# A change to a kernel

A Trainium2 kernel in Tile. Each change is traced through the code before it is run; then its result is given, and at the end why.

## The inputs

From the reference program:

~~~python
D_MODEL = 2048
BATCH = 1
SEQ = 256
DEPTH = 1
N_Q_HEADS = 32
N_KV_HEADS = 4
GROUP = N_Q_HEADS // N_KV_HEADS
HEAD_DIM = 64
ATTN_WIDTH = N_Q_HEADS * HEAD_DIM
KV_WIDTH = N_KV_HEADS * HEAD_DIM
WINDOW = 128
BLOCK = 128
NEG_INF = -1e30
N_BUCKETS = 32
MAX_DISTANCE = 128
LRU_WIDTH = D_MODEL
LRU_BLOCKS = 16
LRU_BLOCK_W = LRU_WIDTH // LRU_BLOCKS
CONV_WIDTH = 4
LRU_C = 8.0
D_FF = 4 * D_MODEL
EPS = 1e-6
IN_SPLITS = (LRU_WIDTH, LRU_WIDTH, ATTN_WIDTH, KV_WIDTH, KV_WIDTH, D_MODEL, D_MODEL)
IN_WIDTH = sum(IN_SPLITS)
kernel_name = "hybrid_rglru_swa_sink_sqrelu_adaln"
_drawn_inputs = setup_inputs
def setup_inputs(seed: int = 0) -> dict:
    key = jax.random.key(seed)
    ks = jax.random.split(key, 24)
    f32 = jnp.float32
    L, D = DEPTH, D_MODEL
    def nrm(k, shape, scale):
        return jax.random.normal(k, shape, f32) * scale
    a_c = jax.random.uniform(ks[12], (L, LRU_WIDTH), f32, 0.9, 0.999)
    a0 = a_c ** (1.0 / LRU_C)
    lam = jnp.log(a0) - jnp.log1p(-a0)
    return {
        "x": nrm(ks[0], (BATCH, SEQ, D), 1.0),
        "c": nrm(ks[1], (BATCH, D), 1.0),
        "w_ada": nrm(ks[2], (L, D, 6 * D), 0.5 * D ** -0.5),
        "b_ada": nrm(ks[3], (L, 6 * D), 0.02),
        "norm1_g": 1.0 + nrm(ks[4], (L, D), 0.02),
        "w_in": nrm(ks[5], (L, D, IN_WIDTH), D ** -0.5),
        "conv_w": nrm(ks[6], (L, CONV_WIDTH, LRU_WIDTH), CONV_WIDTH ** -0.5),
        "conv_b": nrm(ks[7], (L, LRU_WIDTH), 0.02),
        "lru_wa": nrm(ks[8], (L, LRU_BLOCKS, LRU_BLOCK_W, LRU_BLOCK_W), LRU_BLOCK_W ** -0.5),
        "lru_ba": nrm(ks[9], (L, LRU_WIDTH), 0.02),
        "lru_wx": nrm(ks[10], (L, LRU_BLOCKS, LRU_BLOCK_W, LRU_BLOCK_W), LRU_BLOCK_W ** -0.5),
        "lru_bx": nrm(ks[11], (L, LRU_WIDTH), 0.02),
        "lru_lambda": lam,
        "w_lru_out": nrm(ks[13], (L, LRU_WIDTH, D), LRU_WIDTH ** -0.5),
        "w_attn_out": nrm(ks[14], (L, ATTN_WIDTH, D), ATTN_WIDTH ** -0.5),
        "attn_sinks": nrm(ks[15], (L, N_Q_HEADS), 1.0),
        "rel_bias": nrm(ks[16], (N_BUCKETS, N_Q_HEADS), 0.5),
        "w_out": nrm(ks[17], (L, D, D), D ** -0.5),
        "norm2_g": 1.0 + nrm(ks[18], (L, D), 0.02),
        "w_ff1": nrm(ks[19], (L, D, D_FF), D ** -0.5),
        "w_ff2": nrm(ks[20], (L, D_FF, D), D_FF ** -0.5),
        "final_g": 1.0 + nrm(ks[21], (D,), 0.02),
    }
def setup_inputs(seed=0):
    import zlib
    import numpy as np
    out = dict(_drawn_inputs(seed))
    spreads = {}
    factors = {'norm1_g': 8.0,
     'conv_b': 5.788,
     'lru_wa': 2.769,
     'lru_ba': 44.347,
     'lru_bx': 8.0,
     'attn_sinks': 44.551,
     'rel_bias': 3.551,
     'norm2_g': 16.76,
     'final_g': 7.754}
    for name, (base, spread) in spreads.items():
        noise = np.random.default_rng([zlib.crc32(name.encode()), seed]).standard_normal(out[name].shape)
        drawn = base * np.exp(spread * noise) if base else spread * noise
        out[name] = __import__('jax').numpy.asarray(drawn.astype(out[name].dtype))
    for name, factor in factors.items():
        out[name] = (out[name] * factor).astype(out[name].dtype)
    return out
~~~

## The kernel

This version passes the check below.

~~~python
import math
from contextlib import ExitStack
import numpy as np
import concourse.bass as bass
import concourse.tile as tile
from concourse import mybir
from concourse._compat import with_exitstack
F32 = mybir.dt.float32
F32R = mybir.dt.float32r
AF = mybir.ActivationFunctionType
ALU = mybir.AluOpType
PSUM = bass.MemoryType.PSUM
DRAM = bass.MemoryType.DRAM
P = 128
T = 256
KT = 16
NH = 32
HD = 64
NEG = -1e30
EPS = 1e-6
F_K, F_V, F_Q, F_LX, F_LG, F_GA, F_GB = 0, 2, 4, 20, 36, 52, 68
W_IN_ORDER = (list(range(48, 50)) + list(range(50, 52)) + list(range(32, 48)) + list(range(0, 16))
              + list(range(16, 32)) + list(range(52, 68)) + list(range(68, 84)))
RAW_BUFS, WH_BUFS, WCH = 4, 3, 1024
LAG, CC, CG, CV, CS = 2, 1, .6, .3, 2.5
SSD = 4
LAG, CC, CG, CV, CS = 2, 1.0, 0.6, 0.3, 2.5
ADA_LAST, QUIET_OUT, QUIET_FF1 = 0.3, 2, 3
LOOK, CREDIT, Z_FROM, ADA_RATE, ADA_FIRST = 2, 2.3, 12, 0.45, 0.85
PASSES = [(0, 2, 56), (2, 6, 56), (6, 10, 40)]
NATIVE = {(2, u) for u in range(0, 56, 16)}
NATIVE_REST = set()
ADA_ORDER = ([j + KT * s for j in range(KT) for s in (0, 1)] + [KT * s + j for s in (2, 4, 3, 5) for j in range(KT)])
def _done(f):
    return max([k1 for k0, k1, n in PASSES if f < n], default=0)
V_BADA, V_G1, V_CW, V_CB, V_BA, V_BX, V_LAM, V_G2, V_GF, V_C, V_SINK = (
    0, 96, 112, 176, 192, 208, 224, 240, 256, 272, 288)
NV = 288 + 2 * NH
@with_exitstack
def hybrid_layer(ctx: ExitStack, tc: tile.TileContext, x, xt, wada, w_p, w_r, w_f, vec, lruw, relb,
                 onehot, maskc, ident, out):
    nc = tc.nc
    te, ve, se = nc.tensor, nc.vector, nc.scalar
    cp = ctx.enter_context(tc.tile_pool(name="cp", bufs=1))
    wp = ctx.enter_context(tc.tile_pool(name="wp", bufs=2))
    kp = ctx.enter_context(tc.tile_pool(name="kp", bufs=49))
    tp = ctx.enter_context(tc.tile_pool(name="tp", bufs=9))
    sp = ctx.enter_context(tc.tile_pool(name="sp", bufs=2))
    pg = ctx.enter_context(tc.tile_pool(name="pg", bufs=4, space=PSUM))
    pa = ctx.enter_context(tc.tile_pool(name="pa", bufs=4, space=PSUM))
    dp = ctx.enter_context(tc.tile_pool(name="dp", bufs=1, space=DRAM))
    cnt = [0]
    def nm(s):
        cnt[0] += 1
        return f"{s}{cnt[0]}"
    def pair(dt=F32):
        return kp.tile([P, 2, T], dt, tag="k2", name=nm("k"))
    def tmp(shape=(P, 2, T), dt=F32):
        return tp.tile(list(shape), dt, tag="t2", name=nm("t"))
    def bank(shape):
        return pa.tile(list(shape), F32, tag="pa", name=nm("pa"))
    vc = cp.tile([P, NV], F32, name="vc")
    nc.sync.dma_start(out=vc, in_=vec)
    idt = cp.tile([P, P], F32, name="idt")
    nc.sync.dma_start(out=idt, in_=ident)
    xtok = {}
    for b in range(2):
        for q in range(4):
            xtok[b, q] = kp.tile([P, 512], F32, tag="k2", name=nm("xt"))
            nc.sync.dma_start(out=xtok[b, q], in_=xt[b, :, q * 512:(q + 1) * 512])
    ones = cp.tile([P, P], F32, name="ones")
    ve.memset(ones, 1.0)
    eps = cp.tile([P, 1], F32, name="eps")
    ve.memset(eps, EPS)
    def rstd_cols(ss):
        st = sp.tile([P, 8], F32, tag="st", name=nm("st"), bufs=2)
        v, s, r, q = st[:, 0:2], st[:, 2:4], st[:, 4:6], st[:, 6:8]
        ve.tensor_scalar(out=v, in0=ss, scalar1=1.0 / 2048, scalar2=EPS, op0=ALU.mult, op1=ALU.add)
        se.activation(s, v, AF.Sqrt)
        ve.reciprocal(out=r, in_=s)
        ve.scalar_tensor_tensor(out=q, in0=r, scalar=-0.5, in1=r, op0=ALU.mult, op1=ALU.mult)
        ve.tensor_tensor(out=q, in0=q, in1=v, op=ALU.mult)
        ve.scalar_tensor_tensor(out=r, in0=q, scalar=1.5, in1=r, op0=ALU.add, op1=ALU.mult)
        return r
    def rstd_of(accsq):
        ps = bank([P, 2])
        for b in range(2):
            te.matmul(ps[:, b:b + 1], lhsT=accsq[:, b * P:(b + 1) * P], rhs=ones[:, 0:1], start=True, stop=True)
        r = rstd_cols(ps)
        dg = tmp([P, T])
        for b in range(2):
            ve.tensor_scalar(out=dg[:, b * P:(b + 1) * P], in0=idt, scalar1=r[:, b:b + 1], scalar2=None,
                             op0=ALU.mult)
        pr = bank([P, T])
        te.matmul(pr, lhsT=ones, rhs=dg, start=True, stop=True)
        rs = sp.tile([P, T], F32, tag="rs", name=nm("rs"), bufs=1)
        se.activation(rs, pr, AF.Copy)
        return rs
    def sumsq(asq, xt, first):
        if first:
            se.activation(asq, xt, AF.Square)
        else:
            q = tmp([P, T])
            se.activation(q, xt, AF.Square)
            ve.tensor_tensor(out=asq, in0=asq, in1=q, op=ALU.add)
    def split(src, bias=None):
        hl = pair(F32R)
        if bias is None:
            se.activation(hl[:, 0], src, AF.Copy)
            ve.tensor_tensor(out=hl[:, 1], in0=src, in1=hl[:, 0].bitcast(F32), op=ALU.subtract)
        else:
            se.activation(hl[:, 0], src, AF.Identity, bias=bias)
            ve.scalar_tensor_tensor(out=hl[:, 1], in0=src, scalar=bias, in1=hl[:, 0].bitcast(F32),
                                    op0=ALU.add, op1=ALU.subtract)
        return hl
    def w_dma(src, n):
        raw = wp.tile([P, 2048], F32, tag="raw", name=nm("rw"), bufs=RAW_BUFS)
        nc.sync.dma_start(out=raw[:, :n], in_=src)
        return raw, n
    def w_split(raw, n):
        parts = []
        for o in range(0, n, WCH):
            c = min(WCH, n - o)
            wh = wp.tile([P, WCH], F32R, tag="wh", name=nm("wh"), bufs=WH_BUFS)
            se.activation(wh[:, :c], raw[:, o:o + c], AF.Copy)
            wl = wp.tile([P, WCH], F32R, tag="wl", name=nm("wl"), bufs=WH_BUFS)
            ve.tensor_tensor(out=wl[:, :c], in0=raw[:, o:o + c], in1=wh[:, :c].bitcast(F32), op=ALU.subtract)
            parts.append((wh, wl))
        return parts
    def w_load(src, n):
        return w_split(*w_dma(src, n))
    def gemm(parts, o, acts):
        ps = pg.tile([P, T], F32, tag="pg", name=nm("pg"))
        n = len(acts)
        for k, hl in enumerate(acts):
            e = (o + k) * P
            wh, wl = parts[e // WCH]
            w = slice(e % WCH, e % WCH + P)
            te.matmul(ps, lhsT=wh[:, w], rhs=hl[:, 0], start=k == 0, stop=False)
            te.matmul(ps, lhsT=wh[:, w], rhs=hl[:, 1], start=False, stop=False)
            te.matmul(ps, lhsT=wl[:, w], rhs=hl[:, 0], start=False, stop=k == n - 1)
        return ps
    def gemm_native(raw, o, k0, k1):
        ps = pg.tile([P, T], F32, tag="pg", name=nm("pg"))
        for k in range(k0, k1):
            e = (o + k - k0) * P
            te.matmul(ps, lhsT=raw[:, e:e + P], rhs=xs[k // 2][:, k % 2], start=k == k0, stop=k == k1 - 1)
        return ps
    full = [0]
    sc = cp.tile([P, KT], F32, name="sc")
    tc.keep_in_program_order(se.activation(sc, vc[:, V_C:V_C + KT], AF.Sigmoid))
    ve.tensor_tensor(out=sc, in0=sc, in1=vc[:, V_C:V_C + KT], op=ALU.mult)
    tc.keep_in_program_order(se.activation(tmp([P, 1]), ones[:, 0:1], AF.Sqrt))
    scr = cp.tile([P, KT * P], F32, name="scr")
    for q in range(4):
        pc = bank([P, 512])
        dg = tmp([P, 512])
        ve.tensor_tensor(out=dg.rearrange("p (k f) -> p k f", k=4), in0=idt[:, None, :].broadcast_to((P, 4, P)),
                         in1=sc[:, 4 * q:4 * q + 4, None].broadcast_to((P, 4, P)), op=ALU.mult)
        te.matmul(pc, lhsT=ones, rhs=dg, start=True, stop=True)
        se.activation(scr[:, q * 512:(q + 1) * 512], pc, AF.Copy)
    ssq = sp.tile([P, 2, 4], F32, tag="ssq", name="ssq", bufs=1)
    ss1 = sp.tile([P, 2], F32, tag="ss1", name="ss1", bufs=1)
    for b in range(2):
        for q in range(4):
            xq = xtok[b, q]
            if b == 0:
                ve.tensor_tensor_reduce(out=tmp([P, 512]), in0=xq, in1=xq, scale=1.0, scalar=0.0, op0=ALU.mult,
                                        op1=ALU.add, accum_out=ssq[:, b, q:q + 1])
            else:
                se.activation(tmp([P, 512]), xq, AF.Square, accum_out=ssq[:, b, q:q + 1])
    ve.tensor_reduce(out=ss1, in_=ssq, axis=mybir.AxisListType.X, op=ALU.add)
    rs1 = rstd_cols(ss1)
    xs = []
    for q in range(4):
        for b in range(2):
            ve.tensor_scalar(out=xtok[b, q], in0=xtok[b, q], scalar1=rs1[:, b:b + 1], scalar2=None, op0=ALU.mult)
        for j in (2 * q, 2 * q + 1):
            px = bank([P, 512])
            for i in range(2):
                for b in range(2):
                    e = (2 * (j % 2) + i) * P
                    te.transpose(px[:, i * T + b * P:i * T + (b + 1) * P], xtok[b, q][:, e:e + P], idt)
            xs.append(pair())
            se.activation(xs[j].rearrange("p a b -> p (a b)"), px, AF.Copy)
    mod = cp.tile([P, 6 * KT], F32, name="mod")
    ada_next = [0]
    def ada_unit():
        n = ada_next[0]
        ada_next[0] += 1
        raw = wp.tile([P, KT * P], F32, tag="raw", name=nm("ra"), bufs=RAW_BUFS)
        nc.sync.dma_start(out=raw, in_=wada[n])
        c = ADA_ORDER[n]
        r = ve.tensor_tensor_reduce(out=raw, in0=raw, in1=scr, scale=1.0, scalar=vc[:, V_BADA + c:V_BADA + c + 1],
                                    op0=ALU.mult, op1=ALU.add, accum_out=mod[:, c:c + 1])
        if n in (0, 4):
            tc.keep_in_program_order(r)
        return n
    h = [None] * KT
    a1 = cp.tile([P, KT], F32, name="a1")
    def ada_norm1():
        n = ada_unit()
        if n % 2 == 1:
            j = n // 2
            xj = xs[j // 2][:, j % 2]
            ve.scalar_tensor_tensor(out=a1[:, j:j + 1], in0=mod[:, KT + j:KT + j + 1], scalar=1.0,
                                    in1=vc[:, V_G1 + j:V_G1 + j + 1], op0=ALU.add, op1=ALU.mult)
            se.activation(xj, xj, AF.Identity, scale=a1[:, j:j + 1], bias=mod[:, j:j + 1])
            h[j] = split(xj)
    for _ in range(2 * PASSES[0][1] - 2):
        ada_norm1()
    relt = cp.tile([32, NH], F32, name="relt")
    ud = dp.tile([32, 384], F32, name="ud")
    def rel_lines():
        ohc, mkc, ub = (tmp([32, 384]) for _ in range(3))
        for t, src in ((relt, relb), (ohc, onehot), (mkc, maskc)):
            tc.keep_in_program_order(se.dma_start(out=t, in_=src))
        pu = bank([32, 384])
        te.matmul(pu, lhsT=relt, rhs=ohc, start=True, stop=True)
        ve.tensor_tensor(out=ub, in0=pu, in1=mkc, op=ALU.add)
        se.dma_start(out=ud, in_=ub)
    sp4 = cp.tile([P, KT], F32, name="sp4")
    sp8 = cp.tile([P, KT], F32, name="sp8")
    def softplus():
        lam = vc[:, V_LAM:V_LAM + KT]
        t = tmp([P, 6, KT])
        e, s, d, s2, pl, z = (t[:, i] for i in range(6))
        tc.keep_in_program_order(se.activation(e, lam, AF.Abs))
        se.activation(e, e, AF.Exp, scale=-1.0)
        ve.tensor_scalar(out=d, in0=e, scalar1=2.0, scalar2=None, op0=ALU.add)
        ve.reciprocal(out=d, in_=d)
        ve.tensor_tensor(out=s, in0=e, in1=d, op=ALU.mult)
        ve.tensor_tensor(out=s2, in0=s, in1=s, op=ALU.mult)
        ve.tensor_scalar(out=pl, in0=s2, scalar1=1.0 / 15, scalar2=1.0 / 13, op0=ALU.mult, op1=ALU.add)
        for n in (11, 9, 7, 5, 3, 1):
            ve.tensor_tensor(out=pl, in0=pl, in1=s2, op=ALU.mult)
            ve.tensor_scalar(out=pl, in0=pl, scalar1=1.0 / n, scalar2=None, op0=ALU.add)
        ve.tensor_tensor(out=pl, in0=pl, in1=s, op=ALU.mult)
        ve.tensor_scalar(out=z, in0=lam, scalar1=-4.0, scalar2=0.0, op0=ALU.mult, op1=ALU.max)
        ve.scalar_tensor_tensor(out=sp4, in0=pl, scalar=8.0, in1=z, op0=ALU.mult, op1=ALU.add)
        ve.tensor_scalar(out=sp8, in0=sp4, scalar1=-2.0, scalar2=None, op0=ALU.mult)
    res = {}
    cur = [None]
    def add_part(ps, f):
        sc_q = F_Q <= f < F_LX
        if f not in res:
            if f % 2 == 0:
                cur[0] = pair()
            res[f] = cur[0][:, f % 2]
            se.activation(res[f], ps, AF.Copy, scale=0.125 if sc_q else 1.0)
        elif sc_q:
            ve.scalar_tensor_tensor(out=res[f], in0=ps, scalar=0.125, in1=res[f], op0=ALU.mult, op1=ALU.add)
        else:
            ve.tensor_tensor(out=res[f], in0=ps, in1=res[f], op=ALU.add)
    n_pass, ada_due = 0, 0.0
    for k0, k1, n in PASSES:
        kw = k1 - k0
        per = KT // kw
        for u in range(0, n, per):
            nf = min(per, n - u)
            raw = w_dma(w_p[n_pass, :, 0:nf * kw * P], nf * kw * P)
            n_pass += 1
            while h[k1 - 1] is None:
                ada_norm1()
            if (k0, u) in NATIVE:
                for i in range(nf):
                    add_part(gemm_native(raw[0], i * kw, k0, k1), u + i)
            else:
                wts = w_split(*raw)
                for i in range(nf):
                    add_part(gemm(wts, i * kw, h[k0:k1]), u + i)
            ada_due += ADA_FIRST
            while ada_due > 0 and ada_next[0] < 2 * KT:
                ada_norm1()
                ada_due -= 1
    rel_lines()
    softplus()
    while ada_next[0] < 2 * KT:
        ada_norm1()
    units, side = [], []
    w_off = [0]
    def add_unit(run, src=None, n=2048, native=False):
        if src is None:
            src = w_f[full[0]]
            full[0] += 1
        units.append((run, src, n, native))
    def later(cost, fn, *a):
        side.append((cost, fn, a))
    def in_unit(f, fin, nf=1):
        kd = _done(f)
        if kd:
            n = (KT - kd) * nf * P
            src = w_r[w_off[0]:w_off[0] + n * P].rearrange("(p n) -> p n", p=P)
            w_off[0] += n * P
            def run(w):
                for i in range(nf):
                    o = i * (KT - kd)
                    ps = gemm_native(w, o, kd, KT) if f in NATIVE_REST else gemm(w, o, h[kd:])
                    fin(f + i, ps, res[f + i])
            add_unit(run, src, n, f in NATIVE_REST)
        else:
            add_unit(lambda w: fin(f, gemm(w, 0, h), None))
    def in_units(f0, n, fin):
        f = f0
        while f < f0 + n:
            nf = 2 if f + 1 < f0 + n and _done(f) == _done(f + 1) and _done(f) >= KT // 2 else 1
            in_unit(f, lambda f, ps, part: fin(f - f0, ps, part), nf)
            f += nf
    kd = [cp.tile([P, T], F32, name=f"kd{i}") for i in range(4)]
    vtok = cp.tile([P, 2, T], F32, name="vtok")
    def k_fin(f, ps, part):
        for hf in range(2):
            src = slice(64 * hf, 64 * hf + 64)
            for o in range(2):
                ve.tensor_tensor(out=kd[2 * f + hf][64 * o:64 * o + 64, ::-1], in0=ps[src], in1=part[src],
                                 op=ALU.add)
    def v_fin(f, ps, part):
        vr = tmp([P, T])
        ve.tensor_tensor(out=vr[:, ::-1], in0=ps, in1=part, op=ALU.add)
        pt = bank([P, T])
        for b in range(2):
            te.transpose(pt[:, b * P:(b + 1) * P], vr[:, b * P:(b + 1) * P], idt)
        for b in range(2):
            se.activation(vtok[:, b, f * P:(f + 1) * P], pt[:, b * P:(b + 1) * P], AF.Copy)
    tab = {"name": None, "cur": [], "prev": []}
    def table(name, ins):
        if name != tab["name"]:
            tab["name"], tab["prev"], tab["cur"] = name, tab["cur"], []
        for p in tab["prev"]:
            tc.add_manual_dep(ins.ins, p.name,
                              mybir.DependencyInfo(mybir.DependencyClass.NoSync, mybir.DependencyReason.DATA),
                              reason="activation table")
        tab["cur"].append(ins.ins)
    HALVES = ((0, slice(0, 128)), (1, slice(128, 384)))
    ast = {}
    def att_scores(g):
        kv = g // 2
        bt = sp.tile([P, 4, T], F32, tag="bias", name=nm("bt"), bufs=1)
        se.dma_start(out=bt, in_=bass.AP(tensor=ud.tensor, offset=ud.offset + 4 * g * 384,
                                         ap=[[1, P], [384, 4], [1, T]]))
        st = sp.tile([P, 4, 8], F32, tag="ast", name=nm("as"), bufs=2)
        m, ng, dn, es = st[:, 0], st[:, 1], st[:, 2], st[:, 3]
        ss = []
        sink = vc[:, V_SINK + 8 * g:V_SINK + 8 * g + 8]
        for t in range(2):
            q = res[F_Q + 2 * g + t]
            pss = [bank([P, 384]) for _ in range(2)]
            for qs, ks, sl in ((slice(0, 128), slice(128, 256), slice(0, 128)),
                               (slice(128, 256), slice(0, 256), slice(128, 384))):
                for i in range(2):
                    hd = slice(64 * i, 64 * i + 64)
                    te.matmul(pss[i][:, sl], lhsT=q[hd, qs], rhs=kd[kv][hd, ks], start=True, stop=True)
            for i in range(2):
                s = tmp([P, 384])
                for b, sl in HALVES:
                    c = 2 * (2 * t + i) + b
                    ve.tensor_tensor_reduce(out=s[:, sl], in0=pss[i][:, sl], in1=bt[:, 2 * t + i, 0:128 * (b + 1)],
                                            scale=1.0, scalar=sink[:, c:c + 1], op0=ALU.add, op1=ALU.max,
                                            accum_out=m[:, c:c + 1])
                ss.append(s)
        ve.tensor_scalar(out=ng, in0=m, scalar1=-1.0, scalar2=None, op0=ALU.mult)
        ve.tensor_tensor(out=es, in0=sink, in1=m, op=ALU.subtract)
        table("exp", se.activation(es, es, AF.Exp))
        for i in range(4):
            for b, sl in HALVES:
                c = 2 * i + b
                table("exp", se.activation(ss[i][:, sl], ss[i][:, sl], AF.Exp, bias=ng[:, c:c + 1],
                                           accum_out=dn[:, c:c + 1]))
        ve.tensor_tensor(out=dn, in0=dn, in1=es, op=ALU.add)
        ve.reciprocal(out=dn, in_=dn)
        ast[g] = ss, dn
    def att_values(g):
        kv = g // 2
        ss, dn = ast.pop(g)
        vs = slice(64 * kv, 64 * kv + 64)
        for t in range(2):
            po = bank([P, T])
            pvs = []
            for i in (2 * t, 2 * t + 1):
                for b, sl in HALVES:
                    c = 2 * i + b
                    ve.tensor_scalar(out=ss[i][:, sl], in0=ss[i][:, sl], scalar1=dn[:, c:c + 1], scalar2=None,
                                     op0=ALU.mult)
                pt = bank([P, 384])
                for n, j in enumerate((0, 2, 1)):
                    te.transpose(pt[:, n * P:(n + 1) * P], ss[i][:, j * P:(j + 1) * P], idt)
                pv = tmp([P, 384])
                se.activation(pv, pt, AF.Copy)
                pvs.append(pv)
            for kb, cols, pc in ((1, slice(0, 256), slice(0, 256)), (0, slice(128, 256), slice(256, 384))):
                for i in range(2):
                    te.matmul(po[64 * i:64 * i + 64, cols], lhsT=vtok[:, kb, vs], rhs=pvs[i][:, pc],
                              start=kb == 1, stop=kb == 0)
            se.activation(res[F_Q + 2 * g + t], po, AF.Copy)
    def q_fin(f, ps, part):
        ve.scalar_tensor_tensor(out=part, in0=ps, scalar=0.125, in1=part, op0=ALU.mult, op1=ALU.add)
        if f % 2 == 1:
            later(CS, att_scores, f // 2)
            if f > 1:
                later(CV, att_values, f // 2 - 1)
            if f == 15:
                later(CV, att_values, 7)
    lw, ri, ys, cv = {}, {}, {}, {}
    def lru_conv(j):
        if j % 4 == 0:
            lw[0] = sp.tile([P, 4, 2, P], F32, tag="lruw", name=nm("lw"), bufs=1)
            tc.keep_in_program_order(nc.sync.dma_start(out=lw[0], in_=lruw[j // 4]))
        if j % 2 == 0:
            ys[0] = tmp()
        xj, y = res[F_LX + j], ys[0][:, j % 2]
        def cw(k):
            c = V_CW + k * KT + j
            return vc[:, c:c + 1]
        se.activation(y, xj, AF.Identity, scale=cw(3), bias=vc[:, V_CB + j:V_CB + j + 1])
        for d in (3, 2, 1):
            ve.scalar_tensor_tensor(out=y[:, d:], in0=xj[:, :T - d], scalar=cw(3 - d), in1=y[:, d:],
                                    op0=ALU.mult, op1=ALU.add)
        cv[j] = y
    def lru_gates(j):
        xj, y = res[F_LX + j], cv.pop(j)
        pr, pi = bank([P, T]), bank([P, T])
        te.matmul(pr, lhsT=lw[0][:, j % 4, 0], rhs=y, start=True, stop=True)
        te.matmul(pi, lhsT=lw[0][:, j % 4, 1], rhs=y, start=True, stop=True)
        t = ri[j] = tmp()
        r, i = t[:, 0], t[:, 1]
        table("sigmoid", se.activation(r, pr, AF.Sigmoid, bias=vc[:, V_BA + j:V_BA + j + 1]))
        table("sigmoid", se.activation(i, pi, AF.Sigmoid, bias=vc[:, V_BX + j:V_BX + j + 1]))
        ve.tensor_tensor(out=xj, in0=i, in1=y, op=ALU.mult)
    def lru_decay(j):
        r, a = ri[j][:, 0], ri[j][:, 1]
        table("exp", se.activation(a, r, AF.Exp, scale=sp8[:, j:j + 1]))
        table("exp", se.activation(r, r, AF.Tanh, scale=sp4[:, j:j + 1]))
        ve.scalar_tensor_tensor(out=r, in0=a, scalar=1.0, in1=r, op0=ALU.add, op1=ALU.mult)
        se.activation(a, r, AF.Identity, scale=-1.0, bias=ones[:, 0:1])
        ve.scalar_tensor_tensor(out=r, in0=r, scalar=2.0, in1=r, op0=ALU.subtract, op1=ALU.mult)
    def lru_scan(j):
        t = ri.pop(j)
        u = res[F_LX + j]
        table("sqrt", se.activation(t[:, 0], t[:, 0], AF.Sqrt, scale=-1.0))
        ve.tensor_tensor(out=u[:, 1:T], in0=u[:, 1:T], in1=t[:, 0, 1:T], op=ALU.mult)
        ve.tensor_tensor_scan(out=u, data0=t[:, 1], data1=u, initial=0.0, op0=ALU.mult, op1=ALU.add)
    def lx_fin(j, ps, part):
        ve.tensor_tensor(out=part, in0=ps, in1=part, op=ALU.add)
        if j % 4 == 3:
            for i in range(j - 3, j + 1 + LAG):
                if i <= j:
                    later(CC, lru_conv, i)
                if i - LAG >= j - 3:
                    later(CG, lru_gates, i - LAG)
            for i in range(j - 3, j + 1):
                later(0.8, lru_decay, i)
            for i in range(j - 3, j + 1):
                later(1.0, lru_scan, i)
    rec = {}
    c_gelu = math.sqrt(2.0 / math.pi)
    def lru_gelu(j):
        gt = res[F_LG + j]
        t = tmp()
        s, w = t[:, 0], t[:, 1]
        se.activation(s, gt, AF.Square, scale=math.sqrt(0.044715))
        ve.scalar_tensor_tensor(out=s, in0=s, scalar=1.0, in1=gt, op0=ALU.add, op1=ALU.mult)
        table("exp", se.activation(w, s, AF.Tanh, scale=c_gelu))
        ve.scalar_tensor_tensor(out=w, in0=w, scalar=1.0, in1=gt, op0=ALU.add, op1=ALU.mult)
        ve.scalar_tensor_tensor(out=res[F_LX + j], in0=w, scalar=0.5, in1=res[F_LX + j], op0=ALU.mult, op1=ALU.mult)
    def lg_fin(j, ps, part):
        ve.tensor_tensor(out=part, in0=ps, in1=part, op=ALU.add)
        later(1.6, lru_gelu, j)
    bg = [None]
    def branch_gate(f, ps, part):
        if part is None:
            if f % 2 == 0:
                bg[0] = pair()
            res[f] = bg[0][:, f % 2]
            se.activation(res[f], ps, AF.Tanh, scale=0.5)
        else:
            ve.tensor_tensor(out=part, in0=ps, in1=part, op=ALU.add)
            se.activation(part, part, AF.Tanh, scale=0.5)
    att, mg = {}, {}
    def split_att(f):
        att[f] = split(res[F_Q + f])
    def ya_unit(f):
        def run(w):
            if f == 0:
                for j in range(16):
                    rec[j] = split(res[F_LX + j])
            ps = gemm(w, 0, [rec[j] for j in range(16)])
            later(0.4, split_att, f)
            ta = res[F_GA + f]
            ve.scalar_tensor_tensor(out=ta, in0=ta, scalar=1.0, in1=ps, op0=ALU.add, op1=ALU.mult)
        add_unit(run)
    def yb_unit(f):
        def run(w):
            ps = gemm(w, 0, [att[j] for j in range(16)])
            ta, tb = res[F_GA + f], res[F_GB + f]
            ve.scalar_tensor_tensor(out=tb, in0=tb, scalar=1.0, in1=ps, op0=ALU.add, op1=ALU.mult)
            ve.tensor_tensor(out=ta, in0=ta, in1=tb, op=ALU.add)
            mg[f] = split(ta)
        add_unit(run)
    x1, x1p, z = {}, {}, {}
    g1h = cp.tile([P, KT], F32, name="g1h")
    a2 = cp.tile([P, KT], F32, name="a2")
    stat = {}
    def make_z(f):
        t = z[f] = kp.tile([P, 516], F32R, tag="k2", name=nm("z"))
        sh = mod[:, 3 * KT + f:3 * KT + f + 1]
        al = a2[:, f:f + 1]
        se.activation(t[:, 0:256], x1[f], AF.Copy, scale=al)
        ve.scalar_tensor_tensor(out=t[:, 258:514], in0=x1[f], scalar=al, in1=t[:, 0:256].bitcast(F32),
                                op0=ALU.mult, op1=ALU.subtract)
        ve.tensor_copy(t[:, 256:257], sh)
        ve.tensor_tensor(out=t[:, 257:258], in0=sh, in1=t[:, 256:257].bitcast(F32), op=ALU.subtract)
    def out_unit(f):
        def run(w):
            ps = gemm(w, 0, [mg[j] for j in range(16)])
            if f == 0:
                ve.tensor_scalar(out=g1h, in0=mod[:, 2 * KT:3 * KT], scalar1=0.5, scalar2=None, op0=ALU.mult)
                stat[2] = sp.tile([P, T], F32, tag="asq", name=nm("asq"), bufs=1)
            if f % 2 == 0:
                x1p[f // 2] = pair()
                nc.sync.dma_start(out=x1p[f // 2], in_=x[f // 2])
            o = x1[f] = x1p[f // 2][:, f % 2]
            ve.scalar_tensor_tensor(out=o, in0=ps, scalar=g1h[:, f:f + 1], in1=o, op0=ALU.mult, op1=ALU.add)
            sumsq(stat[2], o, f == 0)
            if f == Z_FROM:
                flush(5 * KT)
                ve.scalar_tensor_tensor(out=a2, in0=mod[:, 4 * KT:5 * KT], scalar=1.0, in1=vc[:, V_G2:V_G2 + KT],
                                        op0=ALU.add, op1=ALU.mult)
                for i in range(f):
                    later(0.5, make_z, i)
            if f >= Z_FROM:
                later(0.5, make_z, f)
            if f == 15:
                flush()
                stat[2] = rstd_of(stat[2])
        add_unit(run)
    ff = {}
    def ff1_unit(c, f):
        def run(w):
            ps = pg.tile([P, 258], F32, tag="pg", name=nm("pg"))
            for k in range(KT):
                wh, wl = w[k * P // WCH]
                e = slice(k * P % WCH, k * P % WCH + P)
                te.matmul(ps, lhsT=wh[:, e], rhs=z[k][:, 0:258], start=k == 0, stop=False)
                te.matmul(ps[:, 0:256], lhsT=wh[:, e], rhs=z[k][:, 258:514], start=False, stop=False)
                te.matmul(ps, lhsT=wl[:, e], rhs=z[k][:, 0:258], start=False, stop=k == KT - 1)
            sh = sp.tile([P, 1], F32, tag="sh", name=nm("sh"), bufs=3)
            ve.tensor_reduce(out=sh, in_=ps[:, 256:258], axis=mybir.AxisListType.X, op=ALU.add)
            t = tmp()
            ve.tensor_tensor(out=t[:, 0], in0=ps[:, 0:256], in1=stat[2], op=ALU.mult)
            se.activation(t[:, 0], t[:, 0], AF.Relu, bias=sh)
            se.activation(t[:, 1], t[:, 0], AF.Square)
            ff[c, f] = split(t[:, 1])
        add_unit(run)
    def ff2_unit(c, f):
        def run(w):
            if c == 0:
                flush(5 * KT + f + 1)
            ps = gemm(w, 0, [ff[c, j] for j in range(16)])
            ve.scalar_tensor_tensor(out=x1[f], in0=ps, scalar=mod[:, 5 * KT + f:5 * KT + f + 1], in1=x1[f],
                                    op0=ALU.mult, op1=ALU.add)
            if c == 3:
                if f == 0:
                    stat[3] = sp.tile([P, T], F32, tag="asq", name=nm("asq"), bufs=1)
                if f < 15:
                    sumsq(stat[3], x1[f], f == 0)
                else:
                    stat[4] = tmp([P, T])
                    se.activation(stat[4], x1[f], AF.Square)
                se.activation(x1[f], x1[f], AF.Copy, scale=vc[:, V_GF + f:V_GF + f + 1])
        add_unit(run)
    def flush(n_ada=0):
        while side:
            _, fn, a = side.pop(0)
            fn(*a)
        while ada_next[0] < n_ada:
            ada_unit()
    in_units(F_K, 2, k_fin)
    in_units(F_V, 2, v_fin)
    in_units(F_Q, 16, q_fin)
    in_units(F_LX, 16, lx_fin)
    in_units(F_LG, 16, lg_fin)
    in_units(F_GA, 16, lambda f, ps, part: branch_gate(F_GA + f, ps, part))
    in_units(F_GB, 16, lambda f, ps, part: branch_gate(F_GB + f, ps, part))
    n_ya = len(units)
    n_z = n_ya + 32 + Z_FROM
    n_ff1 = n_ya + 48
    for f in range(16):
        ya_unit(f)
    for f in range(16):
        yb_unit(f)
    for f in range(16):
        out_unit(f)
    for c in range(4):
        for f in range(16):
            ff1_unit(c, f)
        for f in range(16):
            ff2_unit(c, f)
    ready, credit, ada_credit = {}, 0.0, 0.0
    for n, (run, src, size, native) in enumerate(units):
        for j in range(n, min(n + LOOK + 1, len(units))):
            if j not in ready:
                ready[j] = w_dma(*units[j][1:3])[0] if units[j][3] else w_load(*units[j][1:3])
        if n == n_ya:
            flush()
        run(ready[n])
        ready[n] = None
        credit = min(credit + CREDIT * size / 2048, 6.0)
        while credit > 0 and side:
            cost, fn, a = side.pop(0)
            fn(*a)
            credit -= cost
        left = n_z - n
        if n < n_ya:
            ada_credit += size / 2048 * ADA_RATE
        else:
            ada_credit += max(0, 5 * KT - ada_next[0]) / left if left > 0 else ADA_LAST
        if n_ff1 - QUIET_OUT <= n < n_ff1 or n_ff1 + 16 - QUIET_FF1 <= n < n_ff1 + 16:
            continue
        while ada_credit > 0 and ada_next[0] < 6 * KT:
            ada_unit()
            ada_credit -= 1
    def turn(n):
        q, b = divmod(n, 2)
        pt = bank([P, 512]) if n % 2 else pg.tile([P, 512], F32, tag="pg", name=nm("pt"))
        for i in range(4):
            te.transpose(pt[:, i * P:(i + 1) * P], x1[4 * q + i][:, b * P:(b + 1) * P], idt)
        return pt
    turned = [turn(n) for n in range(2)]
    pq = bank([P, 2])
    for b in range(2):
        for n in (3, 4):
            te.matmul(pq[:, b:b + 1], lhsT=stat[n][:, b * P:(b + 1) * P], rhs=ones[:, 0:1], start=n == 3, stop=n == 4)
    rs3 = rstd_cols(pq)
    for n in range(8):
        q, b = divmod(n, 2)
        pt = turned[n] if n < 2 else turn(n)
        o = tmp([P, 512])
        ca = 256 if n == 0 else 512 if n % 2 else 0
        if ca > 0:
            se.activation(o[:, :ca], pt[:, :ca], AF.Copy, scale=rs3[:, b:b + 1])
        if ca < 512:
            ve.tensor_scalar(out=o[:, ca:], in0=pt[:, ca:], scalar1=rs3[:, b:b + 1], scalar2=None, op0=ALU.mult)
        nc.sync.dma_start(out=out[b, :, q * 512:(q + 1) * 512], in_=o)
def _buckets():
    rel = np.arange(128)
    big = 16 + (np.log(np.maximum(rel, 1).astype(np.float32) / np.float32(16)) / np.float32(math.log(8.0))
                * np.float32(16)).astype(np.int32)
    return np.where(rel < 16, rel, np.minimum(big, 31))
def _cols(v):
    return np.asarray(v).reshape(-1, P).T
def _tiles(w):
    k, f = w.shape
    return w.reshape(k // P, P, f // P, P).transpose(2, 1, 0, 3)
def _pack(i):
    a = {k: np.asarray(v) for k, v in i.items()}
    f32 = np.float32
    d = {}
    xt = a["x"][0].T.reshape(8, 2, P, T).transpose(0, 2, 1, 3)
    d["x"] = xt.reshape(8, P, 2, T)
    d["xt"] = a["x"][0].reshape(2, P, KT * P)
    d["wada"] = a["w_ada"][0].T.reshape(6 * KT, P, KT * P)[np.array(ADA_ORDER)]
    wi = _tiles(a["w_in"][0])[np.array(W_IN_ORDER)]
    units = []
    for k0, k1, n in PASSES:
        per = KT // (k1 - k0)
        for u in range(0, n, per):
            w = np.zeros((P, KT * P), f32)
            t = wi[u:min(u + per, n), :, k0:k1].transpose(1, 0, 2, 3).reshape(P, -1)
            w[:, :t.shape[1]] = t
            units.append(w)
    d["w_p"] = np.stack(units)
    na = max(n for _, _, n in PASSES)
    rest, f = [], 0
    for f0, n in ((F_K, 2), (F_V, 2), (F_Q, 16), (F_LX, 16), (F_LG, 16), (F_GA, 16)):
        f = f0
        while f < f0 + n and _done(f):
            nf = 2 if f + 1 < f0 + n and _done(f) == _done(f + 1) and _done(f) >= KT // 2 else 1
            rest.append(wi[f:f + nf, :, _done(f):].transpose(1, 0, 2, 3).reshape(-1))
            f += nf
    d["w_r"] = np.concatenate(rest)
    t1 = _tiles(a["w_ff1"][0])
    t2 = _tiles(a["w_ff2"][0])
    fl = [wi[na:], _tiles(a["w_lru_out"][0]), _tiles(a["w_attn_out"][0]), _tiles(a["w_out"][0])]
    for c in range(4):
        fl += [t1[16 * c:16 * c + 16], t2[:, :, 16 * c:16 * c + 16]]
    d["w_f"] = np.concatenate(fl).reshape(-1, P, 2048)
    vec = np.zeros((P, NV), f32)
    for o, v in ((V_BADA, a["b_ada"]), (V_G1, a["norm1_g"]), (V_CW, a["conv_w"]), (V_CB, a["conv_b"]),
                 (V_BA, a["lru_ba"]), (V_BX, a["lru_bx"]), (V_LAM, a["lru_lambda"]), (V_G2, a["norm2_g"]),
                 (V_GF, a["final_g"]), (V_C, a["c"])):
        cv = _cols(v)
        vec[:, o:o + cv.shape[1]] = cv
    vec[:, V_SINK:] = np.repeat(a["attn_sinks"].reshape(-1), 2)[None, :]
    d["vec"] = vec
    lw = np.stack([a["lru_wa"][0], a["lru_wx"][0]], axis=1)
    d["lruw"] = lw.reshape(4, 4, 2, P, P).transpose(0, 3, 1, 2, 4)
    d["relb"] = a["rel_bias"]
    oh = np.zeros((32, 384), f32)
    mk = np.full((32, 384), NEG, f32)
    b = _buckets()
    for m in range(127, 255):
        oh[b[m - 127], m] = 1.0
        mk[:, m] = 0.0
    d["onehot"], d["maskc"], d["ident"] = oh, mk, np.eye(P, dtype=f32)
    return {k: np.ascontiguousarray(v) for k, v in d.items()}
OUT_SHAPE = (2, P, KT * P)
def kernel(**inputs):
    import concourse.bacc as bacc
    from concourse.bass_utils import run_bass_kernel_spmd
    nc = bacc.Bacc("TRN2", target_bir_lowering=False, num_devices=1)
    arrays, args = {}, []
    for name, v in _pack(inputs).items():
        arrays[f"in_{name}_dram"] = v
        args.append(nc.dram_tensor(f"in_{name}_dram", v.shape, mybir.dt.from_np(v.dtype), kind="ExternalInput").ap())
    args.append(nc.dram_tensor("out_0_dram", OUT_SHAPE, F32, kind="ExternalOutput").ap())
    with tile.TileContext(nc) as tc:
        hybrid_layer(tc, *args)
    r = run_bass_kernel_spmd(nc, [arrays], core_ids=[0])
    o = np.asarray(r.results[0]["out_0_dram"])
    return o.reshape(1, T, KT * P)
~~~

## The check

Each version is built for the chip and then run in the instruction-level simulator with its race detector on. The run must end, and the outputs must be finite and agree with the reference within bounds. A version can fail by a data race, a semaphore race, a deadlock, NaN or inf, wrong values, a read of memory that it has not written, or a refusal by the build. The simulator fills memory that was never written with NaN and refuses most reads of bytes that still belong to an earlier tile. Tile gives a tile its slot at its first write; tiles of one tag take their slots in the order in which the code first writes them, while other ready work may be reordered; a deadlock over slots is found when the kernel is built. The race detector takes semaphore waits and drains, with what follows from them, as order. Queue order serves between TensorE's matmuls and transposes, except in the row-tile case below; on another engine it does not order a compute instruction's write after an earlier compute instruction's read, whatever the distance. It also counts as data races, when nothing orders them, two engines on one PSUM bank and 32-partition quadrant, reads included; two matmuls from different row tiles of one tiling mode into one bank and quadrant; and two Pool instructions in which different Q7 cores both read or both write the same 16 partitions, the cores being counted from each operand's start partition. A wait on an engine's compute instruction covers its earlier compute instructions. Most reads of SBUF or PSUM bytes last written under another tensor's name are refused, padding included.

## Change 1, to the kernel above

~~~diff
--- before.py
+++ after.py
@@ -551,22 +551,62 @@
             se.activation(t[:, 1], t[:, 0], AF.Square)
             ff[c, f] = split(t[:, 1])
         add_unit(run)
-    def ff2_unit(c, f):
+    xk, acc, g2b, gfb, cur2 = {}, {}, {}, {}, {}
+    ssf = sp.tile([P, 2, 4], F32, tag="ssf", name="ssf", bufs=1)
+    def turn_x1(q):
+        for b in range(2):
+            pt = bank([P, 512])
+            for i in range(4):
+                te.transpose(pt[:, i * P:(i + 1) * P], x1[4 * q + i][:, b * P:(b + 1) * P], idt)
+            xk[b, q] = kp.tile([P, 512], F32, tag="k2", name=nm("xk"))
+            se.activation(xk[b, q], pt, AF.Copy)
+    def gate2_line(q):
+        g2b[q] = line_of(mod[:, 5 * KT + 4 * q:5 * KT + 4 * q + 4])
+        gfb[q] = line_of(vc[:, V_GF + 4 * q:V_GF + 4 * q + 4])
+    def line_of(cols):
+        pc = bank([P, 512])
+        dg = tmp([P, 512])
+        ve.tensor_tensor(out=dg.rearrange("p (k f) -> p k f", k=4), in0=idt[:, None, :].broadcast_to((P, 4, P)),
+                         in1=cols[:, :, None].broadcast_to((P, 4, P)), op=ALU.mult)
+        te.matmul(pc, lhsT=ones, rhs=dg, start=True, stop=True)
+        o = kp.tile([P, 512], F32, tag="k2", name=nm("ln"))
+        se.activation(o, pc, AF.Copy)
+        return o
+    def ff2_unit(c, q, u):
         def run(w):
+            if u == 0:
+                for b in range(2):
+                    cur2[b] = pg.tile([P, 512], F32, tag="pg", name=nm("pg"))
+            for k in range(4):
+                wh, wl = w[k // 2]
+                e = slice(k % 2 * 512, k % 2 * 512 + 512)
+                hl = ff[c, 4 * u + k]
+                first, last = u == 0 and k == 0, u == 3 and k == 3
+                for b in range(2):
+                    t = slice(b * P, b * P + P)
+                    te.matmul(cur2[b], lhsT=hl[:, 0, t], rhs=wh[:, e], start=first, stop=False)
+                    te.matmul(cur2[b], lhsT=hl[:, 0, t], rhs=wl[:, e], start=False, stop=False)
+                    te.matmul(cur2[b], lhsT=hl[:, 1, t], rhs=wh[:, e], start=False, stop=last)
+            if u < 3:
+                return
+            for b in range(2):
+                if c == 0:
+                    acc[b, q] = kp.tile([P, 512], F32, tag="k2", name=nm("ac"))
+                    se.activation(acc[b, q], cur2[b], AF.Copy)
+                else:
+                    ve.tensor_tensor(out=acc[b, q], in0=cur2[b], in1=acc[b, q], op=ALU.add)
+                if c == 3:
+                    o, x_ = acc[b, q], xk[b, q]
+                    ve.tensor_tensor(out=o, in0=o, in1=g2b[q], op=ALU.mult)
+                    ve.tensor_tensor(out=o, in0=o, in1=x_, op=ALU.add)
+                    se.activation(x_, o, AF.Square, accum_out=ssf[:, b, q:q + 1])
+                    ve.tensor_tensor(out=o, in0=o, in1=gfb[q], op=ALU.mult)
             if c == 0:
-                flush(5 * KT + f + 1)
-            ps = gemm(w, 0, [ff[c, j] for j in range(16)])
-            ve.scalar_tensor_tensor(out=x1[f], in0=ps, scalar=mod[:, 5 * KT + f:5 * KT + f + 1], in1=x1[f],
-                                    op0=ALU.mult, op1=ALU.add)
-            if c == 3:
-                if f == 0:
-                    stat[3] = sp.tile([P, T], F32, tag="asq", name=nm("asq"), bufs=1)
-                if f < 15:
-                    sumsq(stat[3], x1[f], f == 0)
-                else:
-                    stat[4] = tmp([P, T])
-                    se.activation(stat[4], x1[f], AF.Square)
-                se.activation(x1[f], x1[f], AF.Copy, scale=vc[:, V_GF + f:V_GF + f + 1])
+                later(1.0, turn_x1, q)
+            if c == 1 and q == 0:
+                flush(6 * KT)
+            if c == 1:
+                later(1.0, gate2_line, q)
         add_unit(run)
     def flush(n_ada=0):
         while side:
@@ -593,8 +633,9 @@
     for c in range(4):
         for f in range(16):
             ff1_unit(c, f)
-        for f in range(16):
-            ff2_unit(c, f)
+        for q in range(4):
+            for u in range(4):
+                ff2_unit(c, q, u)
     ready, credit, ada_credit = {}, 0.0, 0.0
     for n, (run, src, size, native) in enumerate(units):
         for j in range(n, min(n + LOOK + 1, len(units))):
@@ -619,27 +660,16 @@
         while ada_credit > 0 and ada_next[0] < 6 * KT:
             ada_unit()
             ada_credit -= 1
-    def turn(n):
-        q, b = divmod(n, 2)
-        pt = bank([P, 512]) if n % 2 else pg.tile([P, 512], F32, tag="pg", name=nm("pt"))
-        for i in range(4):
-            te.transpose(pt[:, i * P:(i + 1) * P], x1[4 * q + i][:, b * P:(b + 1) * P], idt)
-        return pt
-    turned = [turn(n) for n in range(2)]
-    pq = bank([P, 2])
-    for b in range(2):
-        for n in (3, 4):
-            te.matmul(pq[:, b:b + 1], lhsT=stat[n][:, b * P:(b + 1) * P], rhs=ones[:, 0:1], start=n == 3, stop=n == 4)
-    rs3 = rstd_cols(pq)
+    ss3 = sp.tile([P, 2], F32, tag="ss1", name="ss3", bufs=1)
+    ve.tensor_reduce(out=ss3, in_=ssf, axis=mybir.AxisListType.X, op=ALU.add)
+    rs3 = rstd_cols(ss3)
     for n in range(8):
         q, b = divmod(n, 2)
-        pt = turned[n] if n < 2 else turn(n)
-        o = tmp([P, 512])
-        ca = 256 if n == 0 else 512 if n % 2 else 0
-        if ca > 0:
-            se.activation(o[:, :ca], pt[:, :ca], AF.Copy, scale=rs3[:, b:b + 1])
-        if ca < 512:
-            ve.tensor_scalar(out=o[:, ca:], in0=pt[:, ca:], scalar1=rs3[:, b:b + 1], scalar2=None, op0=ALU.mult)
+        o = acc[b, q]
+        if n % 2:
+            se.activation(o, o, AF.Copy, scale=rs3[:, b:b + 1])
+        else:
+            ve.tensor_scalar(out=o, in0=o, scalar1=rs3[:, b:b + 1], scalar2=None, op0=ALU.mult)
         nc.sync.dma_start(out=out[b, :, q * 512:(q + 1) * 512], in_=o)
 def _buckets():
     rel = np.arange(128)
@@ -679,10 +709,10 @@
             f += nf
     d["w_r"] = np.concatenate(rest)
     t1 = _tiles(a["w_ff1"][0])
-    t2 = _tiles(a["w_ff2"][0])
+    t2 = a["w_ff2"][0].reshape(4, 4, 4, P, 4, 512).transpose(0, 4, 1, 3, 2, 5).reshape(4, 16, P, KT, P)
     fl = [wi[na:], _tiles(a["w_lru_out"][0]), _tiles(a["w_attn_out"][0]), _tiles(a["w_out"][0])]
     for c in range(4):
-        fl += [t1[16 * c:16 * c + 16], t2[:, :, 16 * c:16 * c + 16]]
+        fl += [t1[16 * c:16 * c + 16], t2[c]]
     d["w_f"] = np.concatenate(fl).reshape(-1, P, 2048)
     vec = np.zeros((P, NV), f32)
     for o, v in ((V_BADA, a["b_ada"]), (V_G1, a["norm1_g"]), (V_CW, a["conv_w"]), (V_CB, a["conv_b"]),
~~~

### Trace

1. The diff, hunk by hunk.
 - First hunk: adds dicts `xk, acc, g2b, gfb, cur2` and an `sp` tile `ssf`. Adds `turn_x1` (two `pa` banks, two `k2` tiles per call) and `gate2_line`/`line_of` (per line one `pa` bank, one `t2` tile, one `k2` tile). `ff2_unit(c, q, u)` now accumulates token-major in two `pg` banks `cur2[b]` over four units, and keeps `acc[b, q]` in `k2`.
 - Second hunk: 16 ff2 units per `c`, now indexed `(q, u)`.
 - Third hunk: the final `turn` and the `stat[3]`/`stat[4]` matmuls go. `ss3` (tag `ss1`) is reduced from `ssf`, `acc` is scaled in place and stored.
 - Fourth hunk: host packing of `w_ff2` into `t2[c]`.

2. Packing. `w_ff2` is 8192 x 2048. `reshape(4, 4, 4, P, 4, 512)` gives (c, u, k, p, q, col), and the transpose gives (c, q, u, p, k, col). One unit holds 128 x 4 x 512, which is 2048 columns. Unit number 4q+u matches the loop order. In the kernel `wh, wl = w[k // 2]` with `e = k % 2 * 512`: k=0 is columns 0..511 of part 0, k=1 is 512..1023, k=3 is 512..1023 of part 1. The contraction block is `ff[c, 4 * u + k]`, row block 4u+k of chunk c. The values line up.

3. Are the new matmuls legal? The stationary `hl[:, 0, t]` is 128 x 128 float32r. The moving operand is 128 x 512 float32r, and the output is 512 fp32, exactly one 2 KiB bank. `start=first` is set only for u=0, k=0, on the first matmul of each b. Each `cur2[b]` has its own bank, so clearing the bits of one does not clear the other. Three products are summed per k, and `last` falls on u=3, k=3. No other group opens in those banks, so this part is sound.

4. PSUM slots: `pg` has 4 slots, and one q holds 2. The next q takes the other 2 while the first pair drains. `pa` with 4 banks serves `turn_x1` and `line_of`. The total is 8 banks, unchanged.

5. SBUF space: `ssf` adds 32 bytes of data per partition, `ss3` shares the old `ss1` tag, and no pool count changes. The growth is small.

6. First reads of the new names. `ssf[:, b, q]` is written by the Square's `accum_out` for all b and q at c == 3, before the final reduce. `xk` is written by `turn_x1` after c == 0. `g2b`/`gfb` are written by `gate2_line` after c == 1, after `flush(6 * KT)` has made all of `mod`. `xk`, `g2b` and `gfb` are read at c == 3 only. `line_of` repeats the legal shape of the `scr` builder, with `cols[:, :, None]` broadcast over 128.

7. Tag `k2` has `bufs=49`, and many new tiles use it. How many live at once? Its holders by the feed-forward phase are `z` (16, read by every `ff1_unit` up to c=3), `x1p` (8 pairs), `ff[c, f]` (16 pairs from `split`, which calls `pair`), and now `acc` (8), `xk` (8), `g2b` (4) and `gfb` (4). In the old code the standing set was 16 + 8 = 24, plus 16 for ff, so 40.

8. Run c=0. After ff1: z 16 + x1p 8 + ff 16 = 40. At q=0 `acc[0,0]` and `acc[1,0]` make 42. `turn_x1(0)` writes two `xk`, making 44 at most, then the transposes of x1[0..3] are the last readers of x1p[0] and x1p[1], so the count returns to 42. Each further q nets +2: 44, 46, 48 after q=3, with a peak of 50 for q=3 if both `xk` were taken before x1p is freed. Does that peak block? At q=3 the count before the turn is 48. `xk[0,3]` takes slot 49 and `xk[1,3]` waits. Its wait ends when the ff[0] tiles are released by the q=3 matmuls, or when the b=1 transposes, which need only a `pa` bank, finish with x1p[6] and x1p[7]. Both can proceed, so c=0 gets through.

9. Run c=1. Standing: z 16 + xk 8 + acc 8 = 32. ff[1, 0..15] brings 48. After q=0, `gate2_line(0)` wants two tiles: `g2b[0]` is number 49 and `gfb[0]` waits. ff[1] frees as the u units of q=3 run, and these need no new `k2` tile. Blocked copies hold up to 4 `pa` banks and a few `t2` tiles, none of which the ff2 matmuls need. The c=1 matmuls can therefore finish and free 16 slots, and the eight lines obtain theirs.

10. Run c=2. Standing now: z 16 + xk 8 + acc 8 + g2b 4 + gfb 4 = 40. `side` pops one or more entries per unit (credit 2.3, cost 1.0), so all four `gate2_line` calls are issued by the first ff1 unit of c=2. That leaves 49 - 40 = 9 slots. `ff[2, 0]` to `ff[2, 8]` take them, and `ff[2, 9] = split(t[:, 1])` needs a fiftieth.

11. Could any of the 49 be freed first? `z[k]` is read by `ff1_unit(2, 10)` onward and by all of c=3. `ff[2, 0..3]` are read last by unit (c=2, q=3, u=0). To reach that unit, q=0 must take its pair of `pg` banks through u=3, which reads `ff[2, 15]`. `acc` is read and rewritten at c=2 and c=3. `xk`, `g2b` and `gfb` have their only reads under `if c == 3`. Tiles of one tag are first written in code order, so no c=3 work can overtake. `x1p` was already released in step 8. The demand is 40 + 16 = 56 against 49, and every holder waits on work behind `ff[2, 9]`. This is a closed cycle on every schedule.

12. Does a different placement of the lines save it? Without any line, c=2 needs 48 and fits. With all eight it needs 56. The code issues them before c=2's ff tiles, so the shortage is fixed by program text.

13. The tail: `tensor_reduce` of `ssf` [P,2,4] to [P,2], `rstd_cols` on SBUF input and in-place scaling of `acc` all follow tracked dependencies. The removed block's reads of `stat[3]` and `stat[4]` go with their writers. Nothing there fails earlier.

14. Weighing: packing, PSUM grouping and first reads close. The slot count for `k2` does not: 56 live tiles against 49 slots at c=2. It is certain and does not depend on timing, and it would be met while the kernel is built, before any value is computed. The forecast is a deadlock over slots.

Verdict before the run: it deadlocks (chance of passing: 3 in 100).

### Result

The version deadlocked.

~~~text
DeadlockException: Deadlock detected!
Tile k2129_14403 (needed by I-14404, InstActivation from kernel.py::109) is waiting for a slot of tag 'k2' of pool 'kp' (bufs=49); all of that tag's slots are held by ac1684_11514, ac1685_11516, ac1714_11676, ac1715_11678, ac1743_11835, ac1744_11837, ac1772_11994, ac1773_11996, k2048_13791, k2057_13859, k2066_13927, k2075_13995, k2084_14063, k2093_14131, k2102_14199, k2111_14267, k2120_14335, ln1952_13262, ln1955_13268, ln1980_13414, ln1983_13420, ln2008_13566, ln2011_13572, ln2036_13718, ln2039_13724, xk1687_11523, xk1689_11530, xk1717_11685, xk1719_11692, xk1746_11844, xk1748_11851, xk1775_1 [cut]
Tile wh2194_14856 (needed by I-14857, InstActivation from kernel.py::125) is waiting for a slot of tag 'wh' of pool 'wp' (bufs=3); all of that tag's slots are held by wh2185_14816, wh2187_14820, wh2192_14852.
Tile rw2213_14990 (needed by I-14991, InstDMACopy from kernel.py::118) is waiting for a slot of tag 'raw' of pool 'wp' (bufs=4); all of that tag's slots are held by rw2191_14850, rw2196_14884, rw2201_14918, rw2206_14954.
If the tiles on a line above must be live at the same time, raise bufs= for their tag or give some of them another tag.
  line 746, in kernel: with tile.TileContext(nc) as tc:
~~~

## Why change 1 failed

Another version passed the same check. Against the failing version:

~~~diff
--- before.py
+++ after.py
@@ -574,6 +574,10 @@
         return o
     def ff2_unit(c, q, u):
         def run(w):
+            if c == 3 and u == 0:
+                if q == 0:
+                    flush(6 * KT)
+                later(1.0, gate2_line, q)
             if u == 0:
                 for b in range(2):
                     cur2[b] = pg.tile([P, 512], F32, tag="pg", name=nm("pg"))
@@ -603,10 +607,6 @@
                     ve.tensor_tensor(out=o, in0=o, in1=gfb[q], op=ALU.mult)
             if c == 0:
                 later(1.0, turn_x1, q)
-            if c == 1 and q == 0:
-                flush(6 * KT)
-            if c == 1:
-                later(1.0, gate2_line, q)
         add_unit(run)
     def flush(n_ada=0):
         while side:
~~~

Tag `k2` has `bufs=49`. `if c == 1: later(1.0, gate2_line, q)` queues four calls in chunk 1. Each makes two `ln` tiles through `line_of`, so eight stand before chunk 2 begins. Their reads come under `if c == 3`.

In chunk 2, 16 `z` tiles are still needed by later `ff1_unit` calls. With 8 `acc`, 8 `xk` and 8 `ln` they make 40, leaving 9 slots. The message agrees: 8 `ac` names, 8 `ln` names, and nine `k` tiles from `k2048_13791` to `k2120_14335`. The waiting `k2129_14403` is the tenth, `ff[2, 9]`, the `hl` of `split`. The `xk` list is cut; 8 `xk` and 16 `z` complete 49.

The first ff2 group cannot finish without `ff[2, 15]`, and nothing releases a slot earlier. The `wh` and `raw` lines are likely backlog behind it.

The repair deletes the chunk 1 calls and queues `gate2_line` under `if c == 3 and u == 0`. Chunks 2 and 3 then need 16 + 8 + 8 + 16 = 48 during ff1. After the last `ff1_unit` the `z` tiles go, and 32 + 8 = 40 fits. This cures the shortage. The rule comes from the message and the code: a slot is reused only after its tile's last use, read or write.

On a chip. The build stops while the instructions are being ordered, so no program exists and nothing reaches a chip.

The trace in hindsight. The forecast was right. Steps 10 and 11 decided it: 40 standing tiles leave 9 slots, and `ff[2, 9]` needs a fiftieth; the message stops at exactly that tile. Step 8 is false in its count for q=3: `acc[b, 3]` is first written after the matmuls that read `ff[0, 0..15]` last, and the `xk[b, 3]` tiles come after it in code order, so the 16 `ff` slots are free by then; there is no peak of 50 and `xk[1, 3]` does not wait for a slot. The forecast does not rest on this. The result also agrees with step 9: the demand above 49 in chunk 1 did not end in a deadlock, since the wait named belongs to chunk 2. Step 12's count of 48 without the lines is borne out by the passing version. The values, PSUM grouping and tail that steps 2, 3 and 13 closed stand in that passing version too.

To carry over. When a change adds long-lived tiles to a shared tag, count per phase every tile between its first write and last use against `bufs`, including tiles made early for a much later read.
